# A change to a kernel

A Trainium2 kernel in raw Bass. Each change is traced through the code before it is run; then its result is given, and at the end why.

## The inputs

From the reference program:

~~~python
D_MODEL = 1024
BATCH = 1
SEQ = 256
DEPTH = 1
DEC_BATCH = 8
DEC_SEQ = 1
PAST_LEN = 2048
PAGE_SIZE = 128
A_GROUPS = ((128, 1), (512, 4), (2048, 16))
N_A_GROUPS = len(A_GROUPS)
A_HEADS = 8
A_HEAD_DIM = 64
A_ROT_DIM = A_HEAD_DIM // 4
A_BAND = 128
A_SCALE = A_HEAD_DIM ** -0.5
ROPE_THETA = 500000.0
R_HEADS = 4
R_QK_DIM = D_MODEL // R_HEADS
R_V_DIM = 2 * R_QK_DIM
R_CHUNK = 128
R_THETA = 10000.0
D_FF = ((8 * D_MODEL // 3 + 127) // 128) * 128
EPS = 1e-6
NEG = -1e30
A_QKV_W = N_A_GROUPS * A_HEADS * A_HEAD_DIM
R_QK_W = R_HEADS * R_QK_DIM
R_V_W = R_HEADS * R_V_DIM
SPLIT_SIZES = (A_QKV_W, A_QKV_W, A_QKV_W, R_QK_W, R_QK_W, R_V_W, R_V_W, D_MODEL, D_MODEL)
SPLIT_POINTS = tuple(sum(SPLIT_SIZES[:i + 1]) for i in range(len(SPLIT_SIZES) - 1))
D_IN = sum(SPLIT_SIZES)
kernel_name = 'hybrid_dilated_retention_macaron_step'
_drawn_inputs = setup_inputs
def setup_inputs(seed: int = 0) -> dict:
    key = jax.random.key(seed)
    ks = jax.random.split(key, 19)
    f32 = jnp.float32
    def nrm(k, shape, scale):
        return jax.random.normal(k, shape, f32) * scale
    def gain(k, n):
        return 1.0 + 0.05 * jax.random.normal(k, (DEPTH, n), f32)
    kv_tail = (2, A_HEADS, A_HEAD_DIM)
    return {
        'x_prompt': nrm(ks[0], (BATCH, SEQ, D_MODEL), 1.0),
        'x_sample': nrm(ks[1], (DEC_BATCH, DEC_SEQ, D_MODEL), 1.0),
        'cache_kv_a0': nrm(ks[2], (DEPTH, DEC_BATCH, min(A_GROUPS[0][0], PAST_LEN)) + kv_tail, 1.0),
        'cache_kv_a1': nrm(ks[3], (DEPTH, DEC_BATCH, min(A_GROUPS[1][0], PAST_LEN)) + kv_tail, 1.0),
        'cache_kv_a2': nrm(ks[4], (DEPTH, DEC_BATCH, min(A_GROUPS[2][0], PAST_LEN)) + kv_tail, 1.0),
        'state_ret': nrm(ks[5], (DEPTH, DEC_BATCH, R_HEADS, R_QK_DIM, R_V_DIM), 0.5),
        'ffn1_norm': gain(ks[6], D_MODEL),
        'ffn1_in': nrm(ks[7], (DEPTH, D_MODEL, 2 * D_FF), D_MODEL ** -0.5),
        'ffn1_out': nrm(ks[8], (DEPTH, D_FF, D_MODEL), D_FF ** -0.5),
        'mix_norm': gain(ks[9], D_MODEL),
        'w_in': nrm(ks[10], (DEPTH, D_MODEL, D_IN), D_MODEL ** -0.5),
        'a_q_norm': gain(ks[11], A_HEAD_DIM),
        'a_k_norm': gain(ks[12], A_HEAD_DIM),
        'w_pa': nrm(ks[13], (DEPTH, A_HEADS * A_HEAD_DIM, D_MODEL), (A_HEADS * A_HEAD_DIM) ** -0.5),
        'w_pb': nrm(ks[14], (DEPTH, R_V_W, D_MODEL), R_V_W ** -0.5),
        'w_o': nrm(ks[15], (DEPTH, D_MODEL, D_MODEL), D_MODEL ** -0.5),
        'ffn2_norm': gain(ks[16], D_MODEL),
        'ffn2_in': nrm(ks[17], (DEPTH, D_MODEL, 2 * D_FF), D_MODEL ** -0.5),
        'ffn2_out': nrm(ks[18], (DEPTH, D_FF, D_MODEL), D_FF ** -0.5),
    }
def setup_inputs(seed=0):
    import zlib
    import numpy as np
    out = dict(_drawn_inputs(seed))
    spreads = {}
    factors = {'a_q_norm': 8.0, 'ffn2_norm': 3.014}
    for name, (base, spread) in spreads.items():
        noise = np.random.default_rng([zlib.crc32(name.encode()), seed]).standard_normal(out[name].shape)
        drawn = base * np.exp(spread * noise) if base else spread * noise
        out[name] = jnp.asarray(drawn.astype(out[name].dtype))
    for name, factor in factors.items():
        out[name] = (out[name] * factor).astype(out[name].dtype)
    return out
~~~

## The kernel

This version passes the check below. Parts that the changes do not touch are left out, as marked.

~~~python
from contextlib import ExitStack
import numpy as np
import concourse.bass as bass
from concourse import mybir
F32 = mybir.dt.float32
F32R = mybir.dt.float32r
ALU = mybir.AluOpType
ACT = mybir.ActivationFunctionType
AX = mybir.AxisListType
P = 128
D = 1024
KD = D // P
S = 256
B = 8
T = S + B
PAST = 2048
DFF = ((8 * D // 3 + P - 1) // P) * P
FT = DFF // P
GROUPS = ((128, 1), (512, 4), (2048, 16))
G = len(GROUPS)
AH, AE = 8, 64
AW = AH * AE
AT = G * AW // P
RH, RQ, RV = 4, 256, 512
EPS = 1e-6
NEG = -1e30
SCALE = AE ** -0.5
# ... lines 28 to 36 left out
class Phase:
    def __init__(self, index):
        self.kind, self.quads, self.per_quad, self.owner = PHASES[index]
        self.q0 = sum(p[1] for p in PHASES[:index])
        self.out0 = sum(p[1] * p[2] for p in PHASES[:index] if p[3] == self.owner)
        self.previous = PHASES[index - 1][3] if index else self.owner
        self.previous_out = sum(p[1] * p[2] for p in PHASES[:index] if p[3] == self.previous)
# ... lines 44 to 49 stand in the diff
    return (0 if j % 2 == 0 else half_tiles(q, j - 1)) * P
TABLES = {}
_at = 0
for _name, _n in (("eps", 1), ("pad", 7), ("ones", P), ("cos_a", T), ("sin_a", T), ("cos_r", T), ("sin_r", T),
                  ("decay", RH * 2 * P), ("mask", G * 2 * P), ("ident", P), ("blocks", P), ("head", HEADW), ("sel", 2 * AT), ("seq", B * B), ("kdec", RH * 2), ("gamma", RH),
                  ("rsel", B), ("pick", B), ("own_head", AH), ("own_seq", B)):
# ... lines 56 to 67 left out
    half = AE // 8
# ... lines 69 to 87 left out
    mask = np.zeros((P, G, 2, P))
    qi, kj = np.arange(P)[:, None], np.arange(P)[None, :]
    for g, (_, dil) in enumerate(GROUPS):
# ... lines 91 to 111 left out
    row = np.arange(P)
# ... lines 113 to 118 left out
def trunk_step(nc, xT, tables, gains, w16, w11, cache0, cache1, cache2, state_in,
               yT, kT_out, v_out, ret_out, kv0_out, kv1_out, kv2_out, state_out):
    caches, kv_outs = (cache0, cache1, cache2), (kv0_out, kv1_out, kv2_out)
    with ExitStack() as ctx:
# ... lines 123 to 125 left out
            t = nc.alloc_sbuf_tensor_at(name, [P] + shape, dtype, offset=place["at"])
# ... lines 127 to 129 left out
        hh = fixed("hh", [KD, T], F32R)
        hl = fixed("hl", [KD, T], F32R)
# ... lines 132 to 149 left out
        def at(name, offset, shape, dtype=F32):
            return nc.alloc_sbuf_tensor_at(name, [P] + shape, dtype, offset=arena + offset)
        uh = at("uh", 0, [FT, T], F32R)
        ul = at("ul", 23232, [FT, T], F32R)
        silu = at("silu", 46464, [2, T])
        product = at("product", 48576, [2, T])
# ... lines 156 to 160 left out
        pair = at("pair", 58368, [2, 2, T])
# ... lines 162 to 172 left out
        qk = at("qk", 41472, [2 * AT, T])
        v_tok = at("v_tok", 66816, [2, G * AW])
# ... lines 175 to 187 left out
        obh = at("obh", 0, [RH * 4, T], F32R)
        dec_s = at("dec_s", 16896, [G, 64])
        dec_p = at("dec_p", 17664, [G * P + G])
        dec_pT = at("dec_pT", 19232, [G, 64])
        dec_own = at("dec_own", 20000, [G, 64])
# ... lines 193 to 205 stand in the diff
        oal = at("oal", 28800, [4, T], F32R)
        merge_a = at("merge_a", 91392, [2, T])
        merge = at("merge", 93504, [2, T])
        def const(name, rows=P):
            a, b = TABLES[name]
            return tab[0:rows, a:b]
        ident, ones, blocks, head = const("ident"), const("ones"), const("blocks"), const("head")
        eps = const("eps")
# ... lines 214 to 221 stand in the diff
            return ctx.enter_context(nc.semaphore(name))
# ... lines 223 to 228 left out
        out_of = {"act": sem("acc_out_act"), "dve": sem("acc_out_dve")}
        silu_done, u_split, u_hi = sem("silu_done"), sem("u_split"), sem("u_hi")
# ... lines 231 to 258 left out
        small_step = sem("small_step")
# ... lines 260 to 267 stand in the diff
        dec_pe, dec_dve, dec_act, dec_v_done, v_own_done = sem("dec_pe"), sem("dec_dve"), sem("dec_act"), sem("dec_v_done"), sem("v_own_done")
        att_scores, att_masked, att_negmax = sem("att_scores"), sem("att_masked"), sem("att_negmax")
        att_exp, att_prob = sem("att_exp"), sem("att_prob")
        att_turned, att_turned_out = sem("att_turned"), sem("att_turned_out")
        att_pv, att_out = sem("att_pv"), sem("att_out")
# ... lines 273 to 316 left out
        def three_passes(out, n, t, xh, xl, first, last):
            w_hi, w_lo = wh[n % HI_RING][:, t * P:(t + 1) * P], wl[n % RAW_RING][:, t * P:(t + 1) * P]
            nc.tensor.matmul(out, w_hi, xh, start=first, stop=False)
            nc.tensor.matmul(out, w_hi, xl, start=False, stop=False)
            return nc.tensor.matmul(out, w_lo, xh, start=False, stop=last)
        def pe_wait_half(pe, q, j):
            pe.wait_ge(lo_done, 4 * q + j + 1)
        def pe_wait_acc(pe, ph, local, keep):
            if local < keep and ph.q0 and ph.previous != ph.owner:
                behind = (2 if KIND_OF[ph.q0 - 1] == "fo" else keep) - 1 - local
                if behind >= 0:
                    pe.wait_ge(out_of[ph.previous], ph.previous_out - behind)
                return
            value = ph.out0 + local - keep + 1
            if value > 0:
                pe.wait_ge(out_of[ph.owner], value)
        def normed_tile(pe, r):
# ... lines 334 to 346 stand in the diff
            pe_wait_acc(pe, ph, m, 2)
            k = 0
            for j in range(4):
                pe_wait_half(pe, ph.q0 + m, j)
                pe.wait_ge(u_split, FT * r + k + FO_HALVES[j])
                for t in range(FO_HALVES[j]):
                    last = three_passes(acc[bank][:, 0:T], 4 * (ph.q0 + m) + j, t, uh[:, k], ul[:, k], k == 0, k == FT - 1)
                    k += 1
                last.then_inc(pe_half, 1)
# ... lines 356 to 396 left out
        def act_fi_quad(act, ph, qq):
            q = ph.q0 + qq
            r = 0 if ph.q0 < QUADS // 2 else 1
            for j in range(4):
                if j % 2 == 0:
                    i = FT * r + 2 * qq + j // 2
# ... lines 403 to 409 stand in the diff
            r = 0 if ph.q0 < QUADS // 2 else 1
            for j in range(4):
                if j % 2 == 1:
                    i = FT * r + 2 * qq + j // 2
                    dve.wait_ge(pe_half, 4 * q + j + 1)
# ... lines 415 to 421 stand in the diff
            r = 0 if ph.q0 < QUADS // 2 else 1
            for s in range(2):
                i = 2 * qq + s
                pool.wait_ge(out_of["dve"], ph.out0 + 2 * i + 2)
                u_h, u_l = uh[:, i], ul[:, i]
                nc.gpsimd.tensor_copy(u_h, product[:, s]).then_inc(u_hi, 1)
                pool.wait_ge(u_hi, FT * r + i + 1)
                nc.gpsimd.tensor_tensor(u_l, product[:, s], u_h.bitcast(F32), ALU.subtract).then_inc(u_split, 1)
        def act_fo_quad(act, ph, m, norm=None):
# ... lines 431 to 437 left out
        def dve_add_x(dve, ph, m, factor, bank):
            xm = x[:, m]
            nc.vector.scalar_tensor_tensor(xm, acc[bank][:, 0:T], factor, xm, ALU.mult,
                                           ALU.add).then_inc(out_of["dve"], 1)
        def dve_fo_quad(dve, ph, m, norm=None):
# ... lines 443 to 485 left out
        VKIND = {"vr": (vT_ret, 2, v_ret, vs_ret, vr_turned, vr_out, vrs_out),
# ... lines 487 to 761 left out
        def pe_samples_rows(pe, n):
# ... lines 763 to 765 left out
            for i in range(4):
                last = nc.tensor.transpose(bank6[0:B, i * P:(i + 1) * P], qk[:, 4 * n + i, S:T], ident)
            last.then_inc(qks_psum, 1)
        def act_samples_rows(act, n):
            act.wait_ge(qks_psum, n + 1)
            dst = (q_hl[0:B, :] if n < G else k_s)[:, (n % G) * AW:(n % G + 1) * AW]
            nc.scalar.activation(dst, bank6[0:B], ACT.Copy).then_inc(qks_out, 1)
        def dve_samples_low(dve, n):
            dve.wait_ge(qks_out, n + 1)
            cols = slice(n * AW, (n + 1) * AW)
# ... lines 776 to 874 stand in the diff
                pe.wait_ge((kq_mul[0], q_copied)[i % 2], i // 2)
            nc.tensor.matmul(aux67[:, i % 2], pick[:, b:b + 1].to_broadcast([P, P]), q_hl[:, g * AW:(g + 1) * AW], start=True, stop=True).then_inc(qb_psum, 1)
        def act_dec_q(act, i):
            act.wait_ge(qb_psum, i + 1)
            if i >= 2:
                act.wait_ge(kq_mul[1], i // 2)
            nc.scalar.activation(q_spread[:], aux67[:, 1], ACT.Copy).then_inc(q_copied, 1)
        def dec_mul(eng, ops, i):
            eng.wait_ge(kv_in[i % 4], 16 * (i // 4 + 1))
            if i % 2 == 0:
# ... lines 885 to 891 stand in the diff
            if i % 2 == 0:
# ... lines 893 to 899 stand in the diff
        def pe_dec_scores(pe):
            pe.wait_ge(dec_dve, 1)
            pe.wait_ge(kq_done, B * G)
            for g in range(G):
                nc.tensor.transpose(bank6[0:64, g * P:(g + 1) * P], dec_s[:, g], ident)
            for g in range(G):
                for r in range(2):
                    last = nc.tensor.matmul(bank6[32 * r:32 * r + 32, G * P + g:G * P + g + 1],
                                            qk_own[:, 4 * g:4 * g + 4].rearrange("p n b -> p (n b)"),
                                            blocks[:, r * AE:r * AE + 1], start=True, stop=True)
            last.then_inc(dec_pe, 1)
# ... lines 911 to 916 left out
        def act_dec_exp(act):
            act.wait_ge(dec_dve, 3)
            nc.scalar.activation(dec_p[0:64, :], bank6[0:64, 0:NK], ACT.Exp, bias=dec_m[0:64, 1:2], scale=SCALE,
                                 accum_out=dec_m[0:64, 2:3]).then_inc(dec_act, 1)
        def dve_dec_prob(dve):
            dve.wait_ge(dec_act, 1)
            nc.vector.reciprocal(dec_m[0:64, 3:4], dec_m[0:64, 2:3]).then_inc(dec_dve, 1)
            dve.wait_ge(dec_dve, 4)
            nc.vector.tensor_scalar(dec_p[0:64, :], dec_p[0:64, :], dec_m[0:64, 3:4], None,
                                    ALU.mult).then_inc(dec_dve, 1)
            dve.wait_ge(dec_dve, 5)
            for g in range(G):
                nc.vector.tensor_scalar(dec_diag[0:64, g], ident[0:64, 0:64], dec_p[0:64, G * P + g:G * P + g + 1],
                                        None, ALU.mult).then_inc(dec_dve, 1)
# ... lines 931 to 965 stand in the diff
        def pe_dec_gather(pe):
# ... lines 967 to 974 stand in the diff
        def dve_dec_out(dve):
            dve.wait_ge(dec_pe, 3)
# ... lines 977 to 983 stand in the diff
        SPREAD_AT = {18 + i: (2 * i, 2 * i + 1) for i in range(6)}
        SPREAD_AT.update({28 + i: tuple(range(AT + 3 * i, AT + 3 * i + 3)) for i in range(4)})
# ... lines 986 to 994 stand in the diff
            for n in range(2):
                half = slice(n * KD // 2, (n + 1) * KD // 2)
                sp.dma_start(x[:, half], xT[:, half]).then_inc(x_in[n], 16)
# ... lines 998 to 1043 left out
            for n in range(STATES):
# ... lines 1045 to 1049 left out
                ahead = n + 6 if n < 23 else n + 3
                if n >= 2 and ahead < STATES and (n < 23 or n >= 26):
# ... lines 1052 to 1062 stand in the diff
                if KIND_OF[q] in ("pb", "ga"):
                    sp.wait_ge(pe_half, 4 * q + 2)
# ... lines 1065 to 1083 left out
        def _(act):
# ... lines 1085 to 1186 left out
            for t in range(KD):
# ... lines 1188 to 1193 left out
                if t == 0:
                    act.wait_ge(small_pe, 1)
                    nc.scalar.activation(os_sum[:].rearrange("p h b -> p (h b)"), bank4[:, 0:RH * B], ACT.Sqrt,
                                         bias=eps, scale=1.0 / RV).then_inc(small_act, 1)
                if 2 <= t < 2 + RH:
# ... lines 1199 to 1233 stand in the diff
            for m in range(KD):
                nc.scalar.activation(gate_a[:, m], gate_a[:, m], ACT.Sigmoid).then_inc(gate_done, 1)
            for j in range(4):
                for m in (2 * j, 2 * j + 1):
                    act.wait_ge(merge_done, m + 1)
                    nc.scalar.activation(hh[:, m], merge[:, m % 2], ACT.Copy).then_inc(merge_hi, 1)
                act_ahead(act, p_pa.q0, j)
            for m in range(KD):
                act.wait_ge(out_of["dve"], p_wo.out0 + m + 1)
# ... lines 1243 to 1250 left out
        def _(dve):
# ... lines 1252 to 1327 left out
            for t in range(KD):
# ... lines 1329 to 1332 left out
                if t == 1:
                    dve.wait_ge(small_act, 2)
                    nc.vector.reciprocal(os_sum[:], os_sum[:]).then_inc(small_step, 1)
# ... lines 1336 to 1341 left out
                    nc.vector.tensor_tensor(ob[:, :, S:T], ob[:, :, S:T], o_s[:], ALU.mult).then_inc(small_step, 1)
# ... lines 1343 to 1375 stand in the diff
                    nc.vector.tensor_tensor(oal[:, n], oa[:, n], oah[:, n].bitcast(F32),
                                            ALU.subtract).then_inc(oa_split, 1)
            for j in range(4):
# ... lines 1379 to 1385 stand in the diff
                        dve.wait_ge(merge_lo[m % 2], m // 2)
                    nc.vector.tensor_tensor(merge[:, m % 2], merge_a[:, m % 2], gate_b[:, m],
                                            ALU.add).then_inc(merge_done, 1)
                dve.wait_ge(merge_hi, 2 * j + 2)
                nc.vector.tensor_tensor(hl[:, 2 * j + 1], merge[:, 1], hh[:, 2 * j + 1].bitcast(F32),
                                        ALU.subtract).then_inc(merge_lo[1], 1)
# ... lines 1392 to 1398 stand in the diff
                dve_ahead(dve, p_wo.q0 + m // 4, m % 4)
            ffn(fi2, fo2, None)
        @block.gpsimd
        def _(pool):
            def ffn(fi):
# ... lines 1404 to 1440 left out
        def _(pe):
# ... lines 1442 to 1532 left out
            for t in range(KD):
                if t == 0:
                    steps = {4: [small_sum], 5: [first_key], 6: [lambda: pe_dec_q(pe, 1)],
                             7: [lambda: pe_dec_q(pe, 2)]}
                else:
                    steps = {k: [lambda i=3 * t + n: pe_dec_q(pe, i)] for n, k in enumerate((2, 4, 7))}
                if t < V_LAST:
# ... lines 1540 to 1581 stand in the diff
                    pe_wait_acc(pe, p_pa, m, 4)
# ... lines 1583 to 1593 stand in the diff
                             {4: [lambda: k_rows(3 + m)]} if m < 3 else None)
# ... lines 1595 to 1610 left out
    at = np.cumsum([0, G * AW, G * AW, G * AW, RH * RQ, RH * RQ, RH * RV, RH * RV, D, D])
    qa, ka, va, qr, kr, vr, gr, ga, gb = (int(a) for a in at[:9])
# ... lines 1613 to 1616 left out
    pb = unit_array(i["w_pb"][0], [[(k, cols(m * P)) for k in range(16)] for m in range(KD)])
    pa = unit_array(i["w_pa"][0], [[(k, cols(m * P)) for m in range(n, n + 4) for k in range(4)] for n in (0, 4)])
# ... lines 1619 to 1633 left out
    caches = [i[f"cache_kv_a{g}"][0].reshape(B, -1, 2 * AW) for g in range(G)]
# ... lines 1635 to 1649 left out
    for g, (window, _) in enumerate(GROUPS):
# ... lines 1651 to 1654 left out
~~~

## The check

Each version is built for the chip and then run in the instruction-level simulator with its race detector on. The run must end, and the outputs must be finite and agree with the reference within bounds. A version can fail by a data race, a semaphore race, a deadlock, NaN or inf, wrong values, a read of memory that it has not written, or a refusal by the build. The simulator fills memory that was never written with NaN and refuses most reads of bytes that still belong to an earlier tile.

## Change 1, to the kernel above

~~~diff
--- before.py
+++ after.py
@@ -44,6 +44,14 @@
 QUADS = sum(p[1] for p in PHASES)
 KIND_OF = [p[0] for p in PHASES for _ in range(p[1])]
 SLOTS = 4 * QUADS
+def bank_of(ph, i):
+    if ph.kind in ("fo", "pb"):
+        return i % 2
+    if ph.kind == "ga":
+        return (i + 2) % 3
+    if ph.kind in ("pa", "wo") or ph.kind == "fi" and ph.q0:
+        return (3, 1, 2, 0)[i % 4]
+    return i % 4
 def half_tiles(q, j):
     return FO_HALVES[j] if KIND_OF[q] == "fo" else 8
 def half_offset(q, j):
@@ -193,13 +201,13 @@
         dec_diag = at("dec_diag", 20768, [G, 64])
         qk_own = at("qk_own", 21536, [AT, B])
         dec_m = at("dec_m", 21920, [4])
-        att_m = at("att_m", 21952, [2, 4])
+        att_m = at("att_m", 24032, [2, 4])
         q_spread = at("q_spread", 21984, [AW])
-        probT = at("probT", 16896, [6 * P])
+        probT = at("probT", 16896, [2, 6 * P])
         gate_b = at("gate_b", 99584, [KD, T])
         gate_a = at("gate_a", 0, [KD, T])
-        kv = at("kv", 91392, [4, AW])
-        v_own = at("v_own", 85248, [2, AW])
+        kv = [at(f"kv{i}", a, [AW]) for i, a in enumerate((91392, 93440, 95488, 97536, 85248, 87296, 89344, 108160))]
+        v_own = [at("v_own0", 21984, [AW]), at("v_own1", 91392, [AW])]
         prob = at("prob", 85248, [2, G, 2 * P])
         obl = at("obl", 24576, [RH * 4, T], F32R)
         oah = at("oah", 24576, [4, T], F32R)
@@ -214,8 +222,10 @@
         oa_at = TABLES["cos_r"][0]
         oa = tab[:, oa_at:oa_at + 4 * T].rearrange("p (n t) -> p n t", n=4)
         sel = nc.alloc_sbuf_tensor_at("sel", [P, AT * P], F32R, offset=tab_at + 4 * oa_at)
-        acc = [ctx.enter_context(nc.psum_tensor(f"acc{i}", [P, 512], F32)) for i in range(4)]
-        aux45 = ctx.enter_context(nc.psum_tensor("aux45", [P, 2, 512], F32))
+        acc = [ctx.enter_context(nc.psum_tensor(f"acc{i}", [P, 512], F32)) for i in range(3)]
+        att3 = ctx.enter_context(nc.psum_tensor("att3", [P, 3, 512], F32))
+        acc.append(att3[:, 0])
+        aux45 = att3[:, 1:3]
         aux67 = ctx.enter_context(nc.psum_tensor("aux67", [P, 2, 512], F32))
         bank4, bank5, bank6, bank7 = aux45[:, 0], aux45[:, 1], aux67[:, 0], aux67[:, 1]
         def sem(name):
@@ -260,8 +270,8 @@
         small_act = sem("small_act")
         small_pe = sem("small_pe")
         ob_hi, ob_split = sem("ob_hi"), sem("ob_split")
-        kv_in = [sem(f"kv_in{i}") for i in range(4)]
-        att_step = sem("att_step")
+        kv_in = [sem(f"kv_in{i}") for i in range(8)]
+        att_max, att_inv = sem("att_max"), sem("att_inv")
         qb_psum, kq_done = sem("qb_psum"), sem("kq_done")
         q_copied = sem("q_copied")
         kq_mul = [sem("kq_mul_dve"), sem("kq_mul_pool")]
@@ -334,13 +344,13 @@
             return lambda k: pe.wait_ge(normed_lo[k % 2], KD // 2 * r + k // 2 + 1)
         def pe_wide_half(pe, ph, qq, j, wait_x=None, between=None):
             pe_wait_half(pe, ph.q0 + qq, j)
-            pe_wait_acc(pe, ph, 4 * qq + j, 4)
+            pe_wait_acc(pe, ph, 4 * qq + j, 3 if ph.kind == "ga" else 4)
             for k in range(KD):
                 if wait_x is not None:
                     wait_x(k)
                 for step in (between or {}).get(k, ()):
                     step()
-                last = three_passes(acc[j][:, 0:T], 4 * (ph.q0 + qq) + j, k, hh[:, k], hl[:, k], k == 0, k == KD - 1)
+                last = three_passes(acc[bank_of(ph, j if ph.kind == "fi" else 4 * qq + j)][:, 0:T], 4 * (ph.q0 + qq) + j, k, hh[:, k], hl[:, k], k == 0, k == KD - 1)
             last.then_inc(pe_half, 1)
         def pe_fo_quad(pe, ph, m, bank):
             r = 0 if ph.q0 < QUADS // 2 else 1
@@ -403,7 +413,7 @@
                     act.wait_ge(pe_half, 4 * q + j + 1)
                     if i >= 2:
                         act.wait_ge(out_of["dve"], ph.out0 + 2 * (2 * qq + j // 2) - 2)
-                    nc.scalar.activation(silu[:, j // 2], acc[j][:, 0:T], ACT.Silu).then_inc(silu_done, 1)
+                    nc.scalar.activation(silu[:, j // 2], acc[bank_of(ph, j)][:, 0:T], ACT.Silu).then_inc(silu_done, 1)
                 act_ahead(act, q, j)
         def dve_fi_quad(dve, ph, qq):
             q = ph.q0 + qq
@@ -415,7 +425,7 @@
                     dve.wait_ge(silu_done, i + 1)
                     if i >= 2:
                         dve.wait_ge(u_split, i - 1)
-                    nc.vector.tensor_tensor(product[:, j // 2], silu[:, j // 2], acc[j][:, 0:T],
+                    nc.vector.tensor_tensor(product[:, j // 2], silu[:, j // 2], acc[bank_of(ph, j)][:, 0:T],
                                             ALU.mult).then_inc(out_of["dve"], 2)
                 dve_ahead(dve, q, j)
         def pool_fi_quad(pool, ph, qq):
@@ -776,99 +786,111 @@
             nc.vector.tensor_tensor(q_hl[32:PICK, cols], bank6[0:B], q_hl[0:B, cols].bitcast(F32),
                                     ALU.subtract).then_inc(qs_lo, 1)
         def pe_scores(pe, i):
-            h, qb = i // 2, i % 2
+            pair, qb = i // 2, i % 2
             if i:
-                pe.wait_ge(att_masked, i)
-            rows = slice((h % 2) * AE, (h % 2 + 1) * AE)
+                pe.wait_ge(att_masked, 2 * i)
+            else:
+                pe.wait_ge(out_of["act"], p_gb.out0 + KD)
             keys = (qb + 1) * P
-            for g in range(G):
-                t = g * 4 + h // 2
-                last = nc.tensor.matmul(aux45[:, g // 2, (g % 2) * S + (S - keys if qb == 0 else 0):
-                                              (g % 2) * S + S],
-                                        qk[rows, t, qb * P:(qb + 1) * P], qk[rows, AT + t, 0:keys],
-                                        start=True, stop=True)
+            for n in range(G):
+                for r, g in ((0, n), (1, (n + 2) % G)):
+                    rows = slice(r * AE, (r + 1) * AE)
+                    t = 4 * g + pair
+                    last = nc.tensor.matmul(att3[:, g, (r + 1) * S - keys:(r + 1) * S], qk[rows, t, qb * P:(qb + 1) * P],
+                                            qk[rows, AT + t, 0:keys], start=True, stop=True)
             last.then_inc(att_scores, 1)
         def att_view(t, qb):
             return t[:, :, P:2 * P] if qb == 0 else t
-        def dve_scores(dve, i):
-            qb, two = i % 2, i % 2
+        def dve_scores(dve, i, r):
+            qb, n = i % 2, 2 * i + r
             dve.wait_ge(att_scores, i + 1)
-            if i >= 2:
-                dve.wait_ge(att_turned, i - 1)
-            scores = aux45[:].rearrange("p c f -> p (c f)")[:, 0:G * S].rearrange("p (g k) -> p g k", g=G)
+            if i:
+                dve.wait_ge(att_turned, n - 1)
+            else:
+                dve.wait_ge(dec_v_done, 5)
             mask = const("mask").rearrange("p (g k) -> p g k", g=G)
-            nc.vector.tensor_tensor(att_view(prob[:, two], qb), att_view(scores, qb), att_view(mask, qb),
-                                    ALU.add).then_inc(att_masked, 1)
-            dve.wait_ge(att_masked, i + 1)
-            nc.vector.tensor_reduce(att_m[:, two, 0:1], att_view(prob[:, two], qb), AX.XY, ALU.max).then_inc(att_step, 1)
-            dve.wait_ge(att_step, 2 * i + 1)
-            nc.vector.tensor_scalar(att_m[:, two, 1:2], att_m[:, two, 0:1], -SCALE, None,
+            nc.vector.tensor_tensor(att_view(prob[:, r], qb), att_view(att3[:, :, r * S:(r + 1) * S], qb),
+                                    att_view(mask, qb), ALU.add).then_inc(att_masked, 1)
+            dve.wait_ge(att_masked, n + 1)
+            nc.vector.tensor_reduce(att_m[:, r, 0:1], att_view(prob[:, r], qb), AX.XY, ALU.max).then_inc(att_max, 1)
+            dve.wait_ge(att_max, n + 1)
+            nc.vector.tensor_scalar(att_m[:, r, 1:2], att_m[:, r, 0:1], -SCALE, None,
                                     ALU.mult).then_inc(att_negmax, 1)
-        def act_exp(act, i):
-            act.wait_ge(att_negmax, i + 1)
-            view = att_view(prob[:, i % 2], i % 2)
-            nc.scalar.activation(view, view, ACT.Exp, bias=att_m[:, i % 2, 1:2], scale=SCALE,
-                                 accum_out=att_m[:, i % 2, 2:3]).then_inc(att_exp, 1)
-        def dve_sum_inverse(dve, i):
-            dve.wait_ge(att_exp, i + 1)
-            nc.vector.reciprocal(att_m[:, i % 2, 3:4], att_m[:, i % 2, 2:3]).then_inc(att_step, 1)
-        def act_prob(act, i):
-            act.wait_ge(att_step, 2 * i + 2)
-            view = att_view(prob[:, i % 2], i % 2)
-            nc.scalar.activation(view, view, ACT.Copy, scale=att_m[:, i % 2, 3:4]).then_inc(att_prob, 1)
+        def act_exp(act, i, r):
+            act.wait_ge(att_negmax, 2 * i + r + 1)
+            view = att_view(prob[:, r], i % 2)
+            nc.scalar.activation(view, view, ACT.Exp, bias=att_m[:, r, 1:2], scale=SCALE,
+                                 accum_out=att_m[:, r, 2:3]).then_inc(att_exp, 1)
+        def dve_sum_inverse(dve, i, r):
+            dve.wait_ge(att_exp, 2 * i + r + 1)
+            nc.vector.reciprocal(att_m[:, r, 3:4], att_m[:, r, 2:3]).then_inc(att_inv, 1)
+        def act_prob(act, i, r):
+            act.wait_ge(att_inv, 2 * i + r + 1)
+            view = att_view(prob[:, r], i % 2)
+            nc.scalar.activation(view, view, ACT.Copy, scale=att_m[:, r, 3:4]).then_inc(att_prob, 1)
         def att_blocks(i):
             return [(g, kb) for g in range(G) for kb in range(i % 2 + 1)]
-        def turned_copies(i):
-            return 3 * ((i + 1) // 2) + (i + 1) % 2
-        def pe_turn(pe, i):
-            pe.wait_ge(att_prob, i + 1)
-            if i:
+        def turned_copies(i, r):
+            return sum(1 + n % 2 for n in range(i)) * 2 + (1 + i % 2) * (r + 1)
+        def pe_turn(pe, i, r):
+            pe.wait_ge(att_prob, 2 * i + r + 1)
+            if i == 0 and r == 0:
+                pe.wait_ge(v_own_done, 2)
+            elif r == 0:
                 pe.wait_ge(att_out, i)
+            else:
+                pe.wait_ge(att_turned_out, turned_copies(i, 0))
             for n, (g, kb) in enumerate(att_blocks(i)):
                 c = kb * P if i % 2 else P
                 last = nc.tensor.transpose(aux67[:, n // 4, (n % 4) * P:(n % 4 + 1) * P],
-                                           prob[:, i % 2, g, c:c + P], ident)
+                                           prob[:, r, g, c:c + P], ident)
             last.then_inc(att_turned, 1)
-        def turned_copy(eng, i, part):
+        def turned_copy(eng, i, r, part):
             n = len(att_blocks(i))
             a, b = (0, min(n, 4)) if part == 0 else (4, n)
             if a >= b:
                 return
-            eng.wait_ge(att_turned, i + 1)
+            eng.wait_ge(att_turned, 2 * i + r + 1)
             if i:
                 eng.wait_ge(att_pv, i)
             src = aux67[:].rearrange("p c f -> p (c f)")[:, a * P:b * P]
             if part == 0:
-                nc.scalar.activation(probT[:, a * P:b * P], src, ACT.Copy).then_inc(att_turned_out, 1)
+                nc.scalar.activation(probT[:, r, a * P:b * P], src, ACT.Copy).then_inc(att_turned_out, 1)
             else:
-                nc.vector.tensor_copy(probT[:, a * P:b * P], src).then_inc(att_turned_out, 1)
+                nc.vector.tensor_copy(probT[:, r, a * P:b * P], src).then_inc(att_turned_out, 1)
         def pe_pv(pe, i):
-            h, qb = i // 2, i % 2
-            pe.wait_ge(att_turned_out, turned_copies(i))
+            pair = i // 2
+            pe.wait_ge(att_turned_out, turned_copies(i, 1))
             blks = att_blocks(i)
-            out = bank7[(h % 2) * AE:(h % 2 + 1) * AE, 256:256 + P]
             for n, (g, kb) in enumerate(blks):
-                last = nc.tensor.matmul(out, v_tok[:, kb, g * AW + h * AE:g * AW + (h + 1) * AE],
-                                        probT[:, n * P:(n + 1) * P], start=n == 0, stop=n == len(blks) - 1)
+                for r in range(2):
+                    c = g * AW + (2 * pair + r) * AE
+                    last = nc.tensor.matmul(bank7[r * AE:(r + 1) * AE, 256:256 + P], v_tok[:, kb, c:c + AE],
+                                            probT[:, r, n * P:(n + 1) * P], start=n == 0, stop=n == len(blks) - 1)
             last.then_inc(att_pv, 1)
         def act_pv(act, i):
-            h, qb = i // 2, i % 2
+            pair, qb = i // 2, i % 2
             act.wait_ge(att_pv, i + 1)
-            rows = slice((h % 2) * AE, (h % 2 + 1) * AE)
-            nc.scalar.activation(oa[rows, h // 2, qb * P:(qb + 1) * P], bank7[rows, 256:256 + P],
-                                 ACT.Copy).then_inc(att_out, 1)
-        def sp_kv_load(sp, n, part):
-            i = n % (B * G)
-            b, g = i // G, i % G
+            nc.scalar.activation(oa[:, pair, qb * P:(qb + 1) * P], bank7[:, 256:256 + P], ACT.Copy).then_inc(att_out, 1)
+        def kv_rows(b, g, part):
+            return caches[g][b].rearrange("(p d) c -> p d c", d=GROUPS[g][1])[:, 0, part * AW:(part + 1) * AW]
+        def sp_key_load(sp, n):
             if n >= 4:
-                m = n - 4
-                if m < B * G:
-                    sp.wait_ge(kq_done, m + 1)
-                else:
-                    sp.wait_ge(dec_v_done, m - B * G + 1)
-            dil = GROUPS[g][1]
-            src = caches[g][b].rearrange("(p d) c -> p d c", d=dil)[:, 0, part * AW:(part + 1) * AW]
-            sp.dma_start(kv[:, n % 4], src).then_inc(kv_in[n % 4], 16)
+                sp.wait_ge(kq_done, n - 3)
+            sp.dma_start(kv[n % 4][:], kv_rows(n // G, n % G, 0)).then_inc(kv_in[n % 4], 16)
+        def value_at(n):
+            group, b4 = n // 4, n % 4
+            return 4 * ((group + 1) % 2) + b4, 16 * ((group // 2 + 1) + (B * G // 4 if group % 2 else 0))
+        def sp_value_load(sp, n):
+            group, b4 = n // 4, n % 4
+            if group == 0:
+                sp.wait_ge(qb_psum, B * G)
+            elif group == 1:
+                sp.wait_ge(kq_done, B * G - 4 + b4 + 1)
+            else:
+                sp.wait_ge(dec_v_done, group - 1)
+            at_, _ = value_at(n)
+            sp.dma_start(kv[at_][:], kv_rows(4 * (group // G) + b4, group % G, 1)).then_inc(kv_in[at_], 16)
         def pe_dec_q(pe, i):
             b, g = i // G, i % G
             if i >= 2:
@@ -885,7 +907,7 @@
                 eng.wait_ge(qb_psum, i + 1)
             else:
                 eng.wait_ge(q_copied, i // 2 + 1)
-            ops.tensor_tensor(kv[:, i % 4], kv[:, i % 4], aux67[:, 0] if i % 2 == 0 else q_spread[:],
+            ops.tensor_tensor(kv[i % 4][:], kv[i % 4][:], aux67[:, 0] if i % 2 == 0 else q_spread[:],
                               ALU.mult).then_inc(kq_mul[i % 2], 1)
         def dve_dec_k(dve, i):
             b, g = i // G, i % G
@@ -893,7 +915,7 @@
                 dec_mul(dve, nc.vector, i)
             dve.wait_ge(kq_mul[i % 2], i // 2 + 1)
             out = dec_s[:, g].rearrange("p (r n b) -> p n r b", r=2, b=B)[:, :, :, b]
-            nc.vector.tensor_reduce(out, kv[:, i % 4].rearrange("p (n r e) -> p n r e", r=2, e=AE), AX.X,
+            nc.vector.tensor_reduce(out, kv[i % 4][:].rearrange("p (n r e) -> p n r e", r=2, e=AE), AX.X,
                                     ALU.add).then_inc(kq_done, 1)
         def dve_dec_own(dve):
             nc.vector.tensor_tensor(qk_own[:], qk[:, 0:AT, S:T], qk[:, AT:2 * AT, S:T], ALU.mult).then_inc(dec_dve, 1)
@@ -931,35 +953,38 @@
         def pe_dec_turn(pe):
             pe.wait_ge(dec_dve, 5 + G)
             for g in range(G):
-                nc.tensor.transpose(bank5[:, g * 64:(g + 1) * 64], dec_p[0:64, g * P:(g + 1) * P], ident[0:64, 0:64])
-            nc.tensor.matmul(bank4[0:B, 0:G * 64], const("rsel", 64), dec_diag[0:64].rearrange("p g r -> p (g r)"),
+                nc.tensor.transpose(bank6[:, g * 64:(g + 1) * 64], dec_p[0:64, g * P:(g + 1) * P], ident[0:64, 0:64])
+            nc.tensor.matmul(bank6[0:B, G * 64:2 * G * 64], const("rsel", 64), dec_diag[0:64].rearrange("p g r -> p (g r)"),
                              start=True, stop=True).then_inc(dec_pe, 1)
         def act_dec_turn(act):
             act.wait_ge(dec_pe, 2)
             for g in range(G):
                 nc.scalar.activation(dec_pT[:, g].rearrange("p (c h b) -> p h c b", c=2, b=4),
-                                     bank5[:, g * 64:(g + 1) * 64].rearrange("p (h c b) -> p h c b", c=2, b=4),
+                                     bank6[:, g * 64:(g + 1) * 64].rearrange("p (h c b) -> p h c b", c=2, b=4),
                                      ACT.Copy).then_inc(dec_act, 1)
-            nc.scalar.activation(dec_own[0:B].rearrange("p g r -> p (g r)"), bank4[0:B, 0:G * 64],
+            nc.scalar.activation(dec_own[0:B].rearrange("p g r -> p (g r)"), bank6[0:B, G * 64:2 * G * 64],
                                  ACT.Copy).then_inc(dec_act, 1)
         def pe_dec_own(pe):
             pe.wait_ge(dec_act, 2 + G)
             for g in range(G):
                 for n in range(4):
-                    nc.tensor.matmul(bank5[:, n * 16:(n + 1) * 16].rearrange("p (r b) -> p r b", r=2),
+                    nc.tensor.matmul(acc[2][:, n * 16:(n + 1) * 16].rearrange("p (r b) -> p r b", r=2),
                                      v_s[0:B, g * AW + n * P:g * AW + (n + 1) * P],
                                      dec_own[0:B, g].rearrange("p (r n b) -> p n r b", r=2, b=B)[:, n],
                                      start=g == 0 and n == 0, stop=False, skip_group_check=True)
-        def pe_dec_v(pe, i):
-            b, g = i // G, i % G
-            n0 = B * G + i
-            pe.wait_ge(kv_in[n0 % 4], 16 * (n0 // 4 + 1))
-            nc.tensor.matmul(aux67[32 * (b % 4):32 * (b % 4) + 32, b // 4],
-                             dec_pT[:, g, 32 * (b // 4):32 * (b // 4) + 32], kv[:, n0 % 4],
-                             start=g == 0, stop=g == G - 1).then_inc(dec_v_done, 1)
+        def pe_dec_v(pe, group):
+            half, g = group // G, group % G
+            for b4 in range(4):
+                at_, count = value_at(4 * group + b4)
+                pe.wait_ge(kv_in[at_], count)
+            for b4 in range(4):
+                at_, _ = value_at(4 * group + b4)
+                last = nc.tensor.matmul(aux67[32 * b4:32 * b4 + 32, half], dec_pT[:, g, 32 * half:32 * half + 32],
+                                        kv[at_][:], start=g == 0, stop=g == G - 1)
+            last.then_inc(dec_v_done, 1)
         def dve_dec_own_rows(dve, half):
-            dve.wait_ge(dec_v_done, B * G // 2 * (half + 1))
-            nc.vector.tensor_tensor(v_own[:, half].rearrange("p (h e) -> p h e", h=AH),
+            dve.wait_ge(dec_v_done, G * (half + 1))
+            nc.vector.tensor_tensor(v_own[half][:].rearrange("p (h e) -> p h e", h=AH),
                                     aux67[:, half].rearrange("p (h e) -> p h e", h=AH),
                                     const("own_head").unsqueeze(2).to_broadcast([P, AH, AE]),
                                     ALU.mult).then_inc(v_own_done, 1)
@@ -967,8 +992,8 @@
             pe.wait_ge(v_own_done, 2)
             for half in range(2):
                 for n in range(4):
-                    out = bank5[:, n * 16:(n + 1) * 16].rearrange("p (r b) -> p r b", r=2)[:, :, 4 * half:4 * half + 4]
-                    last = nc.tensor.matmul(out, v_own[:, half, n * P:(n + 1) * P],
+                    out = acc[2][:, n * 16:(n + 1) * 16].rearrange("p (r b) -> p r b", r=2)[:, :, 4 * half:4 * half + 4]
+                    last = nc.tensor.matmul(out, v_own[half][:, n * P:(n + 1) * P],
                                             const("own_seq").rearrange("p (r b) -> p r b", r=2),
                                             start=False, stop=half == 1 and n == 3, skip_group_check=True)
             last.then_inc(dec_pe, 1)
@@ -977,7 +1002,7 @@
             for r in range(2):
                 rows = slice(r * AE, (r + 1) * AE)
                 nc.vector.tensor_copy(oa[rows, :, S:T],
-                                      bank5[rows, 0:64].rearrange("p (n r b) -> p n r b", r=2, b=B)[:, :, r]
+                                      acc[2][rows, 0:64].rearrange("p (n r b) -> p n r b", r=2, b=B)[:, :, r]
                                       ).then_inc(dec_dve, 1)
         DEC_DVE = 5 + G + 2
         fi1, fo1, p_qr, p_kr, p_vr, p_gr, p_qk, p_v, p_gb, p_pb, p_ga, p_pa, p_wo, fi2, fo2 = phases
@@ -986,9 +1011,10 @@
         V_TURNED = {t: t - 4 for t in range(4, AT)}
         V_LAST = 4
         QS_TURNED = {9: (0,), 10: (1,), 11: (2,)}
-        DEC_V = {2: range(0, 4), 3: range(4, 9), 4: range(9, 14), 5: range(14, 19), 6: range(19, 24)}
-        ATT_AT = 7
-        OA_SPLIT = {0: (0,), 1: (1,), 4: (2,), 7: (3,)}
+        DEC_V = {2: (5,), 3: (2,), 4: (1, 6), 5: (3, 7)}
+        ATT_AT = 5
+        ATT = AH
+        OA_SPLIT = {0: (0,), 1: (1,), 3: (2,), 6: (3,)}
         block = ctx.enter_context(nc.Block())
         @block.sync
         def _(sp):
@@ -1052,11 +1078,13 @@
                     sp_state_load(sp, ahead)
             sp.wait_ge(qk_done, 2 * AT)
             sp.dma_start(kT_out, qk[:, AT:2 * AT]).then_inc(stored, 16)
-            for n in range(2 * B * G):
-                sp_kv_load(sp, n, n // (B * G))
+            for n in range(B * G):
+                sp_key_load(sp, n)
                 if n == B * G // 2:
                     sp.wait_ge(v_out_sem, AT)
                     sp.dma_start(v_out.rearrange("(c p) f -> p c f", c=2), v_tok[:]).then_inc(stored, 16)
+            for n in range(B * G):
+                sp_value_load(sp, n)
             for q in range(p_pb.q0 + 2, fi2.q0):
                 sp.wait_ge(pe_half, 4 * q)
                 roll_more(sp, 2)
@@ -1199,35 +1227,40 @@
                     split_ob(t - 2)
                 act.wait_ge(pe_half, 4 * p_gb.q0 + t + 1)
                 nc.scalar.activation(gate_b[:, t], acc[t % 4][:, 0:T], ACT.Sigmoid).then_inc(out_of["act"], 1)
-            def att(i):
-                if i >= 2:
-                    act_pv(act, i - 2)
-                if i % 2:
-                    turned_copy(act, i - 1, 0)
-                if i < 16:
-                    act_exp(act, i)
-                    act_prob(act, i)
-                if i >= 1 and i % 2 == 0:
-                    turned_copy(act, i - 1, 0)
-                if i == 16:
-                    act_pv(act, i - 1)
+            def att(u):
+                i, second = divmod(u - ATT_AT, 2)
+                if u < ATT_AT:
+                    return
+                if second:
+                    if i < ATT:
+                        act_exp(act, i, 1)
+                    if 1 <= i <= ATT:
+                        act_pv(act, i - 1)
+                    if i < ATT:
+                        act_prob(act, i, 0)
+                        act_prob(act, i, 1)
+                        turned_copy(act, i, 0, 0)
+                else:
+                    if 1 <= i <= ATT:
+                        turned_copy(act, i - 1, 1, 0)
+                    if i < ATT:
+                        act_exp(act, i, 0)
             def split_oa(n):
-                act.wait_ge(att_out, 4 * n + 4)
+                act.wait_ge(att_out, 2 * n + 2)
                 nc.scalar.activation(oah[:, n], oa[:, n], ACT.Copy).then_inc(oa_hi, 1)
             for i in range(16):
                 if i == 0:
                     act_dec_exp(act)
-                if i >= ATT_AT:
-                    att(i - ATT_AT)
+                att(i)
                 act_ahead(act, p_pb.q0 + i // 4, i % 4)
                 if i == 1:
                     act_dec_turn(act)
             act.wait_ge(dec_dve, DEC_DVE)
             for t in range(KD):
-                att(16 - ATT_AT + t)
+                att(16 + t)
                 act_ahead(act, p_ga.q0 + t // 4, t % 4)
                 act.wait_ge(pe_half, 4 * p_ga.q0 + t + 1)
-                nc.scalar.activation(gate_a[:, t], acc[t % 4][:, 0:T], ACT.Copy).then_inc(out_of["act"], 1)
+                nc.scalar.activation(gate_a[:, t], acc[bank_of(p_ga, t)][:, 0:T], ACT.Copy).then_inc(out_of["act"], 1)
                 for n in OA_SPLIT.get(t, ()):
                     split_oa(n)
             act.wait_ge(out_of["act"], p_ga.out0 + KD)
@@ -1343,33 +1376,40 @@
                 dve_ahead(dve, p_gb.q0 + t // 4, t % 4)
             def pb_tile(m):
                 dve.wait_ge(pe_half, 4 * p_pb.q0 + 2 * m + 2)
-                nc.vector.tensor_tensor(gate_b[:, m], gate_b[:, m], acc[m % 4][:, 0:T],
+                nc.vector.tensor_tensor(gate_b[:, m], gate_b[:, m], acc[bank_of(p_pb, m)][:, 0:T],
                                         ALU.mult).then_inc(out_of["dve"], 1)
-            def att(i):
-                if i < 16:
-                    dve_scores(dve, i)
-                if i < 16:
-                    dve_sum_inverse(dve, i)
-                if i >= 1:
-                    turned_copy(dve, i - 1, 1)
+            def att(u):
+                i, second = divmod(u - ATT_AT, 2)
+                if u < ATT_AT:
+                    return
+                if second:
+                    if i < ATT:
+                        dve_sum_inverse(dve, i, 0)
+                        dve_sum_inverse(dve, i, 1)
+                        turned_copy(dve, i, 0, 1)
+                else:
+                    if i < ATT:
+                        dve_scores(dve, i, 0)
+                    if 1 <= i <= ATT:
+                        turned_copy(dve, i - 1, 1, 1)
+                    if i < ATT:
+                        dve_scores(dve, i, 1)
             for i in range(16):
                 if i == 0:
                     dve_dec_max(dve)
                 if i == 1:
                     dve.wait_ge(out_of["act"], p_gb.out0 + KD)
                     dve_dec_prob(dve)
-                if i == 5:
-                    dve_dec_own_rows(dve, 0)
-                if i == ATT_AT:
-                    dve_dec_own_rows(dve, 1)
+                if i in (ATT_AT, ATT_AT + 1):
+                    dve_dec_own_rows(dve, i - ATT_AT)
+                att(i)
+                if i == ATT_AT + 2:
                     dve_dec_out(dve)
-                if i >= ATT_AT:
-                    att(i - ATT_AT)
                 if i % 2:
                     pb_tile(i // 2)
                 dve_ahead(dve, p_pb.q0 + i // 4, i % 4)
             for t in range(KD):
-                att(16 - ATT_AT + t)
+                att(16 + t)
                 dve_ahead(dve, p_ga.q0 + t // 4, t % 4)
                 for n in OA_SPLIT.get(t, ()):
                     dve.wait_ge(oa_hi, n + 1)
@@ -1379,7 +1419,7 @@
                 for m in (2 * j, 2 * j + 1):
                     dve.wait_ge(pe_half, 4 * p_pa.q0 + j + 1)
                     dve.wait_ge(gate_done, m + 1)
-                    nc.vector.tensor_tensor(merge_a[:, m % 2], gate_a[:, m], acc[m % 4][:, 0:T],
+                    nc.vector.tensor_tensor(merge_a[:, m % 2], gate_a[:, m], acc[bank_of(p_pa, m)][:, 0:T],
                                             ALU.mult).then_inc(out_of["dve"], 1)
                     dve.wait_ge(out_of["dve"], p_pa.out0 + m + 1)
                     if m >= 2:
@@ -1392,7 +1432,7 @@
                 dve_ahead(dve, p_pa.q0, j)
             for m in range(KD):
                 dve.wait_ge(pe_half, 4 * p_wo.q0 + m + 1)
-                dve_add_x(dve, p_wo, m, 1.0, m % 4)
+                dve_add_x(dve, p_wo, m, 1.0, bank_of(p_wo, m))
                 dve_sum_square(dve, 2, m)
                 if m == KD - 1:
                     dve_norm(dve, 2)
@@ -1540,42 +1580,46 @@
                     steps[1] = [lambda: pe_v_tile(pe, p_v, AT - V_LAST + t)]
                 pe_wide_half(pe, p_gb, t // 4, t % 4, between=steps)
             pe.wait_ge(ob_split, RH)
-            def att_steps(i):
+            def att_steps(u):
                 steps = {k: [] for k in range(KD)}
-                if i < 16:
-                    steps[0 if i else 5].append(lambda: pe_scores(pe, i))
-                if i >= 2:
-                    steps[2].append(lambda: pe_pv(pe, i - 2))
-                if i == 0:
-                    steps[2].append(lambda: pe_dec_gather(pe))
-                    steps[5].insert(0, lambda: pe.wait_ge(dec_dve, DEC_DVE))
-                if i >= 1:
-                    steps[5 if i % 2 else 7].append(lambda: pe_turn(pe, i - 1))
-                if i == 16:
-                    steps[7].append(lambda: pe_pv(pe, i - 1))
+                i, second = divmod(u - ATT_AT, 2)
+                if u == 0:
+                    steps[5].append(lambda: pe_dec_scores(pe))
+                if u == 1:
+                    steps[7].append(lambda: pe_dec_turn(pe))
+                if u == 2:
+                    steps[3].append(lambda: pe_dec_own(pe))
+                for n, k in enumerate(DEC_V.get(u, ())):
+                    steps[k].append(lambda n=n: pe_dec_v(pe, sum(len(DEC_V[w]) for w in DEC_V if w < u) + n))
+                if u == ATT_AT + 2:
+                    steps[6].append(lambda: pe_dec_gather(pe))
+                if u < ATT_AT:
+                    return steps
+                if second:
+                    if 1 <= i <= ATT:
+                        steps[0].append(lambda: pe_pv(pe, i - 1))
+                    if i < ATT:
+                        steps[7].append(lambda: pe_turn(pe, i, 0))
+                else:
+                    if i < ATT:
+                        steps[1].append(lambda: pe_scores(pe, i))
+                    if 1 <= i <= ATT:
+                        steps[4].append(lambda: pe_turn(pe, i - 1, 1))
                 return steps
             for i in range(16):
                 m = i // 2
                 pe_wait_half(pe, p_pb.q0 + i // 4, i % 4)
                 if i % 2 == 0:
-                    pe_wait_acc(pe, p_pb, m, 4)
-                steps = att_steps(i - ATT_AT) if i >= ATT_AT else {k: [] for k in range(KD)}
-                if i == 0:
-                    steps[5].append(lambda: pe_dec_scores(pe))
-                if i == 1:
-                    steps[7].append(lambda: pe_dec_turn(pe))
-                if i == 2:
-                    steps[3].append(lambda: pe_dec_own(pe))
-                for n, v in enumerate(DEC_V.get(i, ())):
-                    steps[4 + n if i == 2 else (1, 3, 4, 6, 7)[n]].append(lambda v=v: pe_dec_v(pe, v))
+                    pe_wait_acc(pe, p_pb, m, 2)
+                steps = att_steps(i)
                 for t in range(8):
                     for step in steps[t]:
                         step()
                     k = 8 * (i % 2) + t
-                    last = three_passes(acc[m % 4][:, 0:T], 4 * p_pb.q0 + i, t, obh[:, k], obl[:, k], k == 0, k == 15)
+                    last = three_passes(acc[bank_of(p_pb, m)][:, 0:T], 4 * p_pb.q0 + i, t, obh[:, k], obl[:, k], k == 0, k == 15)
                 last.then_inc(pe_half, 1)
             for t in range(KD):
-                pe_wide_half(pe, p_ga, t // 4, t % 4, between=att_steps(16 - ATT_AT + t))
+                pe_wide_half(pe, p_ga, t // 4, t % 4, between=att_steps(16 + t))
             for j in range(4):
                 pe_wait_half(pe, p_pa.q0, j)
                 for m in (2 * j, 2 * j + 1):
@@ -1583,11 +1627,11 @@
                     for k in range(4):
                         if m == 0:
                             pe.wait_ge(oa_split, k + 1)
-                        last = three_passes(acc[m % 4][:, 0:T], 4 * p_pa.q0 + j, 4 * (m % 2) + k, oah[:, k], oal[:, k],
+                        last = three_passes(acc[bank_of(p_pa, m)][:, 0:T], 4 * p_pa.q0 + j, 4 * (m % 2) + k, oah[:, k], oal[:, k],
                                             k == 0, k == 3)
                 last.then_inc(pe_half, 1)
             def k_rows(n):
-                pe.wait_ge(att_out, 16)
+                pe.wait_ge(att_out, ATT)
                 pe_samples_rows(pe, n)
             for m in range(KD):
                 pe_wide_half(pe, p_wo, m // 4, m % 4, (lambda k: pe.wait_ge(merge_lo[k % 2], k // 2 + 1)) if m == 0 else None,
~~~

### Trace

1. Hunks in order.
- `bank_of` maps phase and tile to an accumulator bank.
- Arena: `att_m` to 24032, `probT` [2, 768], eight `kv` tiles, `v_own` split.
- PSUM: `acc` 0..2, `att3` over banks 3..5, `acc[3]` = `att3[:, 0]`.
- Semaphores: `kv_in` x8, `att_step` split into `att_max` and `att_inv`.
- `pe_wide_half`: keep 3 for "ga". fi readers use `bank_of`.
- Attention goes by head pair; key and value loads separate.
- Decode turn moves to bank6; decode output moves to `acc[2]`.
- `dec_v` goes by groups of four; the schedules, `OA_SPLIT`, pb keep 2, `bank_of` in pa/wo and `k_rows` follow.

2. SBUF bytes. `probT` spans 16896..23040, row 1 from 19968. It covers dec_s, dec_p, dec_pT, dec_own, dec_diag, qk_own, dec_m and the start of `v_own[0]` (21984..24032). `att_m` is 24032..24064, below `obl` at 24576. Could a `probT` write reach `v_own[0]` before the gather reads it? For i=0, row 1 gets 384 columns, ending at 21504. For i=1, `turned_copy(1,1,0)` writes 19968..22016 and waits for `att_turned >= 4`. That increment follows `pe_turn(1,1)` at u=9, behind `pe_dec_gather` at u=7 on TensorE, where matmuls complete in program order. `dec_pT` was last read at u=5, before any turn. ACT and DVE uses of dec_m precede `dec_dve` 5. Row 0 of i=1 ends at 19968 and waits for `att_turned` 3.

3. `kv` tiles. Slots 4..6 are 85248..91392, exactly `prob`. `value_at` gives even groups slots 4..7 and odd groups 0..3. `dve_scores(0, r)` waits `dec_v_done` 5, so groups 0..4 are read, group 4 being the last in slots 4..6. `v_own[1]` at 91392 is slot 0; its writer waits `dec_v_done` 6, after group 5. `v_own[0]` overlays `q_spread`, whose readers are finished once `kq_done` is 24, which `pe_dec_scores` waited for. Slot 7 is 108160..110208, past gate_b's end at 108032. Who else lives there, and the owner of 85248 before the group-0 load, stand in left-out lines; the `qb_psum` 24 wait matches a q_hl tile of 6144 bytes there, but the placement is not printed.

4. `kv_in` counts. Keys: 24 loads over 4 slots, 96 each. Group 1 wants 16*(1+6)=112, group 3 128, group 5 144. Even groups want 16, 32, 48. Reloads: group 1, b4=0 waits `kq_done` 21 (key 20, slot 0); group 2 waits `dec_v_done` 1, group 5 waits 4, which is group 3 done. No slot has two loads in flight, so the shared-semaphore hazard the Trainium skill's DMA page warns of does not arise.

5. Decode banks. `pe_dec_turn` overwrites bank6, holding scores that DVE and ACT read; it waits `dec_dve` 8, after `dec_act` 1. Columns reach 384. `pe_dec_own` waits `dec_act` 5 (1+3+1) before group 0 writes bank6 at u=2 step 5. `acc[2]` was last used by gb tile 6: pb m=0 waits gb outputs minus 1 (seven), m=1 waits all eight. pb uses banks 0 and 1 only, so the open accumulation in `acc[2]` keeps its bits: only its first matmul has start, and the gather adds with start False, as the Trainium skill's PSUM page requires.

6. `dec_v` groups. DEC_V gives group 0 at u=2, 1 at u=3, 2 and 3 at u=4, 4 and 5 at u=5. Half 0 is groups 0..2 in bank6, and `dve_dec_own_rows(0)` waits 3. Half 1 is bank7, wait 6. DVE reads bank6 while PE writes bank7. The four outputs use separate quadrants, with start only at g=0. `pe_turn(0,0)` waits `v_own_done` 2 before overwriting bank6.

7. Accumulator banks.
- ga tiles 0,1,2 use banks 2,0,1 and wait pb outputs minus 2, 1, 0. Tile 0 needs `dve_dec_out` (DVE trip 7), before pb m=5 (trip 11). Tile 1 needs m=6, tile 2 m=7. Tile 3 waits ga output 1, bank 2 again.
- pa m=0..3 use 3,1,2,0 and wait ga outputs 5,6,7,8. The last ga users are tile 5 of bank 1 (6), tile 6 of bank 2 (7) and tile 7 of bank 0 (8): equal. Bank 3 was last read by `dve_scores(7,1)`, before turn (7,1) on PE.
- wo and fi2 keep the same order modulo 4 with keep 4. fo2 waits out0-1, which with increments of 2 means all fi2 products.

8. `pe_scores`. Rows 0..63 and 64..127 are different row tiles, and two of those in one bank at once collide. The order is (r0,g0),(r1,g2),(r0,g1),(r1,g0),(r0,g2),(r1,g1). Is (r1,g0) concurrent with (r0,g0)? Between them stands (r0,g1), in the same row tile as (r0,g0), and MATMULs start in order; neighbours never share a bank. The first call waits all gb outputs for bank 3. Banks 4 and 5: PE has already waited `dec_dve` 8 and `dec_act` 5, behind both readers' earlier work. Later calls wait `att_masked` 2i, both halves read.

9. Prob and turns. `dve_scores(i,r)` waits `att_turned` n-1 = 2(i-1)+r+1, the turn of the same row. i=1, r=0: 1. i=7, r=1: 14. `turned_copies`: (0,0)=1, (0,1)=2, (1,0)=4, (1,1)=6, (7,1)=24; even trips have one copy of three blocks, odd have 4+2. Turn (i,1) waits the copies of (i,0); turn (i+1,0) waits `att_out` i+1, after `pe_pv(i)`, which waited every copy. Bank7 is therefore never written while ACT or DVE reads it. `pe_pv` alternates r in different quadrants of bank7 (starts at 0 and 64), so both groups may be open. `probT` reuse waits `att_pv` i.

10. Could the four streams lock up? Trip u=7: PE scores(1), turn(0,1) at step 4, gather at step 6; DVE scores(1,0), scores(1,1) waiting turned 2 (step 4), then `dve_dec_out` waiting `dec_pe` 3 (step 6). Trip u=8: PE pv(0) at step 0; ACT exp(1,1), pv copy, prob(1,0), prob(1,1), then copy(1,0,0), waiting turn(1,0) at step 7, which needs `att_prob` 3 and `att_out` 1, both earlier on ACT. Trip u=5: PE scores at step 1, group 4 at step 3; DVE own_rows(0) wants 3, scores want 5. No cycle. The last pair: scores u=19, turns u=20 and 21, pv u=22.

11. Ends. `split_oa(n)` waits `att_out` 2n+2; pv copy i falls at u=2i+8, so n=3 needs u=22, t=6, matching `OA_SPLIT`. `oah` overlays obl; the split follows the wait on a ga `pe_half`, so pb is finished. oa's sample columns are covered by `act.wait_ge(dec_dve, DEC_DVE)`, 10. `k_rows` waits `att_out` 8, all eight.

12. SP order. Group 5's loads wait `dec_v_done` 4 (u=4); the cache rolls after them begin on `pe_half` at u=8, so the loads hold nothing back.

13. Weighing. Every changed access closed on a printed wait. The riskiest is the value load into slots 4..7: `prob` is closed by `dec_v_done` 5, while slot 7's neighbours are not printed. The forecast is a pass, with the remaining doubt on that placement.

Verdict before the run: it passes the check (chance of passing: 80 in 100).

### Result

The version failed with a data race.

~~~text
PsumBankConflict: PSUM bank conflict (core 0): PE WRITE(att3) and the earlier PE WRITE(att3) both use PSUM bank 3, partitions 0-31, and nothing orders them: the earlier instruction is PE instruction #4505 and engine PE is only synchronized with PE instructions through #4451. PSUM collision: two Tensor Engine matmuls from different row tiles (stationary operands at SBUF partitions 0 and 64, tiling mode 64x128) write the same PSUM bank quadrant (partitions 0-127 and 0-127) without ordering. The PE array runs different row tiles of one tiling mode concurrently; on trn2 this is NRT error 1004 (PSUM_COLLISION) at 4 or more fp32 columns per matmul and silently wrong sums at 1-2 columns.
Prior Instruction I-10542 :  PE Matmult wait:S[acc_out_act]>=76 out=[dt.float32@att3_set+128:[[1536, 128], [1, 128]]] in=[dt.float32@qk_114_set+3168:[[6336, 64], [1, 128]], dt.float32@qk_114_set:[[6336, 64], [1, 128]]] start_tensor_calc=True stop_tensor_calc=True tile_size=(64, 128) tile_position=(0, 0) 
Current Instruction I-10545 :  PE Matmult out=[dt.float32@att3_set+384:[[1536, 128], [1, 128]]] in=[dt.float32@qk_114_set+408672:[[6336, 64], [1, 128]], dt.float32@qk_114_set+405504:[[6336, 64], [1, 128]]] start_tensor_calc=True stop_tensor_calc=True tile_size=(64, 128) tile_position=(64, 0) 
~~~

## Trying a fix

The prior write, I-10542, goes to `att3` at 128 from row tile (0, 0); the current one, I-10545, goes to 384 from (64, 0). With i = 0 and `keys` = 128 these are (r0,g0) and (r1,g0), the first and fourth matmuls of `pe_scores`, both in bank 3. The loop `for r, g in ((0, n), (1, (n + 2) % G))` keeps only neighbours off one bank. Step 8 took start order for completion: (r0,g1) between them holds back no (64, 0) matmul, and PE is synchronised only through #4451. The pairs (r1,g2)/(r0,g2) and (r0,g1)/(r1,g1) have the same slip. A repair that keeps this bank map needs a completion wait or an explicit drain on PE between the rows in each bank. Counting each row on `att_scores` supplies it for all three banks without another semaphore; DVE must still wait for both rows.

~~~diff
--- before.py
+++ after.py
@@ -793,16 +793,18 @@
                 pe.wait_ge(out_of["act"], p_gb.out0 + KD)
             keys = (qb + 1) * P
-            for n in range(G):
-                for r, g in ((0, n), (1, (n + 2) % G)):
-                    rows = slice(r * AE, (r + 1) * AE)
+            for r in range(2):
+                rows = slice(r * AE, (r + 1) * AE)
+                if r:
+                    pe.wait_ge(att_scores, 2 * i + 1)
+                for g in range(G):
                     t = 4 * g + pair
                     last = nc.tensor.matmul(att3[:, g, (r + 1) * S - keys:(r + 1) * S], qk[rows, t, qb * P:(qb + 1) * P],
                                             qk[rows, AT + t, 0:keys], start=True, stop=True)
-            last.then_inc(att_scores, 1)
+                last.then_inc(att_scores, 1)
         def att_view(t, qb):
             return t[:, :, P:2 * P] if qb == 0 else t
         def dve_scores(dve, i, r):
             qb, n = i % 2, 2 * i + r
-            dve.wait_ge(att_scores, i + 1)
+            dve.wait_ge(att_scores, 2 * i + 2)
             if i:
                 dve.wait_ge(att_turned, n - 1)
~~~

Each call now counts `att_scores` to 2i + 1 after row 0, waits for it, and reaches 2i + 2 after row 1. Both `dve_scores` calls wait for 2i + 2, so DVE reads no bank while PE writes it; the next row 0 follows `att_masked` 2(i + 1). PE waits only for its own earlier matmul, so no cycle arises. The doubt is a later fault hidden by this one, chiefly kv slot 7 and other left-out placements. Chance of passing: 77 in 100.

The patched version passed the check.

The pass confirms the wait on `att_scores` 2i + 1 between rows and the `dve_scores` wait on 2i + 2 together; neither was run alone, and the patched version was not run on a chip. It cures the fault but orders more than the banks need: (r1,g2) could overlap (r0,g0), yet all of row 1 now waits for all of row 0. The change's overlap of the two row tiles is given up; head pairs and the bank map stay. No other printed place needs the same mend. The try's words that (r0,g1) "holds back no (64, 0) matmul" say more than the messages show: matmuls start in program order, so (r0,g1) must start first. What the message shows is that no semaphore orders the two writes.

## Why change 1 failed

The deciding rule is in the message and in the Trainium skill's PSUM page: different row tiles may not access one bank together, and software must keep them apart.

Before the change a call of `pe_scores` used one `rows` slice, and `pe.wait_ge(att_masked, i)` stood before the next call, so every change of row tile in the attention scores had a semaphore.

Chip harm is unclear (not run). Whether (r0,g1), queued between the two writes in the first one's row tile, keeps them apart in time is not settled here. The message names error 1004 for such collisions at 4 or more fp32 columns per matmul.

The trace in hindsight. Step 8 went wrong. It named the exact pair and closed it with "Between them stands (r0,g1), in the same row tile as (r0,g0), and MATMULs start in order; neighbours never share a bank". An order of starts is no semaphore between the PSUM writes. Matmuls start and end in program order, yet those of different row tiles run concurrently. The order that the step itself wrote out has both rows on g=0, and the only wait in `pe_scores` stood before the loop. Step 13 repeated the slip with "Every changed access closed on a printed wait": no wait stood between these two writes.

The trace left slot 7 and the owner of 85248 open, since no printed line shows what else is placed there, and put its remaining doubt there. The patched version passes with those placements untouched, so that doubt pointed away from the fault.

To carry over. When matmuls of different row tiles, such as those with stationary operands at partitions 0 and 64, are interleaved, list the bank of every output between two semaphore waits that cover the completion of the earlier matmuls; two row tiles of one tiling mode in one bank and quadrant need such a completion wait or an explicit drain on PE between them, or separate banks, whatever matmul of that mode is queued between them.
